# A change to a kernel

A Trainium2 kernel in Tile. Each change is traced through the code before it is run; then its result is given, and at the end why.

## The inputs

From the reference program:

~~~python
D_MODEL = 1024
BATCH = 1
SEQ = 256
DEPTH = 2
CHUNK = 64
SSD_HEAD_DIM = 64
SSD_WIDTH = D_MODEL // 2
SSD_HEADS = SSD_WIDTH // SSD_HEAD_DIM
SSD_GROUPS = 2
SSD_HPG = SSD_HEADS // SSD_GROUPS
SSD_STATE = 64
SSD_CONV = 4
SSD_XBC = SSD_WIDTH + 2 * SSD_GROUPS * SSD_STATE
RWKV_HEAD_DIM = 64
RWKV_WIDTH = D_MODEL // 4
RWKV_HEADS = RWKV_WIDTH // RWKV_HEAD_DIM
RWKV_DECAY_RANK = 32
RWKV_ICLR_RANK = 32
RWKV_GATE_RANK = 64
RWKV_SPLITS = [RWKV_WIDTH, RWKV_WIDTH, RWKV_WIDTH, RWKV_DECAY_RANK, RWKV_ICLR_RANK, RWKV_GATE_RANK]
RWKV_IN = sum(RWKV_SPLITS)
RWKV_GN_EPS = 64e-5
GLA_VALUE_DIM = 64
GLA_WIDTH = D_MODEL // 4
GLA_HEADS = GLA_WIDTH // GLA_VALUE_DIM
GLA_KEY_DIM = GLA_VALUE_DIM // 2
GLA_QK_WIDTH = GLA_HEADS * GLA_KEY_DIM
GLA_GATE_RANK = 16
GLA_GATE_TEMP = 16.0
MIX_WIDTH = SSD_WIDTH + RWKV_WIDTH + GLA_WIDTH
IN_SPLITS = [SSD_WIDTH, SSD_XBC, SSD_HEADS, RWKV_IN, GLA_QK_WIDTH, GLA_QK_WIDTH, GLA_WIDTH, GLA_WIDTH, GLA_GATE_RANK]
N_GROUPS = 4
~~~

The reference program's inputs, by name, type and shape:

~~~text
x: float32 [1, 256, 1024]
ln_in_g: float32 [1024]
ln_in_b: float32 [1024]
w_in: float32 [2, 1024, 2968]
ssd_conv_w: float32 [2, 4, 768]
ssd_conv_b: float32 [2, 768]
ssd_dt_bias: float32 [2, 8]
ssd_a_log: float32 [2, 8]
ssd_d: float32 [2, 8]
ssd_norm_g: float32 [2, 512]
rwkv_mu: float32 [2, 896]
rwkv_w0: float32 [2, 256]
rwkv_w2: float32 [2, 32, 256]
rwkv_a0: float32 [2, 256]
rwkv_a2: float32 [2, 32, 256]
rwkv_g2: float32 [2, 64, 256]
rwkv_k_k: float32 [2, 256]
rwkv_k_a: float32 [2, 256]
rwkv_r_k: float32 [2, 4, 64]
rwkv_ln_g: float32 [2, 256]
rwkv_ln_b: float32 [2, 256]
gla_w_a2: float32 [2, 16, 128]
gla_b_a: float32 [2, 128]
gla_norm_g: float32 [2, 256]
w_out: float32 [2, 1024, 1024]
ln1_g: float32 [2, 1024]
ln1_b: float32 [2, 1024]
moe_w_rg: float32 [2, 1024, 4]
moe_b_rg: float32 [2, 4]
moe_w_re: float32 [2, 1024, 32]
moe_b_re: float32 [2, 32]
moe_w_gate: float32 [2, 32, 1024, 512]
moe_w_up: float32 [2, 32, 1024, 512]
moe_w_down: float32 [2, 32, 512, 1024]
ln2_g: float32 [2, 1024]
ln2_b: float32 [2, 1024]
~~~

## The kernel

This version passes the check below. Parts that the changes do not touch are left out, as marked.

~~~python
import math
from contextlib import ExitStack, nullcontext
import concourse.bass as bass
import concourse.tile as tile
from concourse import mybir
from concourse.bass import ds
from concourse._compat import with_exitstack
F32 = mybir.dt.float32
F32R = mybir.dt.float32r
I32 = mybir.dt.int32
AF = mybir.ActivationFunctionType
OP = mybir.AluOpType
AX = mybir.AxisListType
L, T, D = 2, 256, 1024
N_IN = 2968
# ... lines 16 to 36 stand in the diff
            z1=(256, 256), gk=(2312, 128), gv=(2440, 256))
ORDER = ("r", "v", "bc", "x0", "x1", "gk", "gv", "gg", "z0", "z1")
OUTS = (0, 1, 2, 3)
RA = (0, 0, 1, 1)
XG = (0, 1, 2)
LX = 1
WE = 1
SP = 2
FIRST = "lrq"
FT = "ddds"
Q2 = ("xxxx", "xxxx", "xxxx", "rrrr", "rrrr", "rrrr", "rrrr")
QT = ("rrrr",) * 4
# ... lines 49 to 52 left out
SUBV = 2
# ... lines 54 to 57 left out
for _n, _c in [("cw", 24), ("cb", 6), ("sng", 4), ("mu", 7), ("w0", 2), ("a0", 2), ("kk", 2),
               ("ka", 2), ("rk", 2), ("lng", 2), ("lnb", 2), ("ba", 1), ("gng", 2), ("D", 4),
               ("g1", 8), ("b1", 8), ("gx", 8), ("bx", 8)]:
# ... lines 61 to 76 left out
def hybrid_trunk(ctx, tc, x, w_in, w_sm, pp, sw, rows, w_r, lnv, cst, w_out,
                 w_gate, w_up, w_down, out, dbg=None, stages=None):
    nc = tc.nc
    const = ctx.enter_context(tc.tile_pool(name="const", bufs=1))
    ring = ctx.enter_context(tc.tile_pool(name="ring", bufs=NR))
    hring = ctx.enter_context(tc.tile_pool(name="hring", bufs=NH))
    wk = ctx.enter_context(tc.tile_pool(name="wk", bufs=1))
    sm = ctx.enter_context(tc.tile_pool(name="sm", bufs=SMB))
# ... lines 85 to 96 left out
    def ps(*shape, tag=None):
        t = tag or cur[0]
        t = "r" if t == "x" else t
        return shaped(psp.tile([128, 512], F32, tag="ps_" + t, name="ps", bufs=PB[t]), shape)
    def w512(*shape, name="w", tag=None):
        t = tag or cur[0]
        return shaped(wk.tile([128, 512], F32, tag="w_" + t, name=name, bufs=WB[t]), shape)
    def w256(*shape, name="w", tag=None):
        t = (tag or cur[0]) + "h"
        return shaped(wk.tile([128, 264], F32, tag="w_" + t, name=name, bufs=WB[t]), shape)
    def quarters(name, tag=None):
        return [[w512(512, name=name, tag=tag) for n in range(2)] for t in range(2)]
    def small(n, name, bufs=None, dt=F32):
        return sm.tile([128, n], dt, tag=name, name=name, bufs=bufs)
    mm = nc.tensor.matmul
# ... lines 112 to 117 left out
    def act(out, in_, func, **kw):
        i = nc.scalar.activation(out, in_, func, **kw)
        if func in tabs:
            chain_t(i)
        return i
    def tables(name):
        chain_t(nc.scalar.preload_act_table_set(name))
    def after(a, b):
        tc.add_manual_dep(a.ins, b.ins.name, mybir.DependencyInfo(mybir.DependencyClass.NoSync,
                                                                  mybir.DependencyReason.DATA), reason="order")
    V = nc.vector
    G = nc.gpsimd
    flat = lambda a: a.rearrange("p a b -> p (a b)")
# ... lines 131 to 144 left out
    ROWS = const.tile([128, L, 52], F32, name="ROWS")
    nc.sync.dma_start(out=C[:, 0:NC0], in_=cst[:, 0:NC0])
    nc.sync.dma_start(out=P, in_=pp.rearrange("l p n -> p l n"))
    def constants(l, i, k):
# ... lines 149 to 156 left out
        elif i == 2:
# ... lines 158 to 160 left out
            if l == 0:
                nc.sync.dma_start(out=ROWS, in_=bass.AP(tensor=rows.tensor, offset=rows.offset,
                                                        ap=[[0, 128], [52, L], [1, 52]]))
    def c(name, n=None, off=0):
        o = CC[name] + off
        return C[:, o:o + n]
    ident = c("ident", 128)
# ... lines 168 to 173 stand in the diff
        o = PP[name] + i
        return P[:, l, o:o + n]
    SEL = const.tile([64, 8], F32, name="SEL")
    half = {}
    def stats(h, t, n):
        if t not in half:
            half[t] = small(2 * 6, "bst%d" % t).rearrange("p (c s) -> p c s", c=2), set()
        half[t][1].add(n)
        V.bn_stats(out=half[t][0][:, n, :], in_=h[t][n])
    def norm_stats(h, t):
        for n in range(2):
            if t not in half or n not in half[t][1]:
                stats(h, t, n)
        stv = half.pop(t)[0]
        mv = small(2, "bmv%d" % t)
        rs = small(3, "brs%d" % t)
        V.bn_aggr(out=mv, in_=flat(stv))
        V.tensor_scalar(rs[:, 0:1], mv[:, 1:2], 1e-5, None, op0=OP.add)
        G.tensor_tensor(out=rs[:, 1:2], in0=rs[:, 0:1], in1=mhalf, op=OP.pow)
        return mv[:, 0:1], rs[:, 1:2], rs[:, 2:3]
    def normalize(h, dst, t):
        mean, rstd, nm = norm_stats(h, t)
        V.scalar_tensor_tensor(nm, mean, -1.0, rstd, op0=OP.mult, op1=OP.mult)
        V.tensor_scalar(dst[t][0], h[t][0], mean, rstd, op0=OP.subtract, op1=OP.mult)
        act(dst[t][1], h[t][1], AF.Identity, scale=rstd, bias=nm)
    DP = const.tile([128, L, 25], F32, name="DP")
    def setup():
        for l in range(L):
            G.tensor_scalar(DP[:, l, 0:7], p_(l, "mu", 0, 7), -1.0, 1.0, op0=OP.mult, op1=OP.add)
            G.tensor_scalar(DP[:, l, 7:11], p_(l, "w0", 0, 4), 0.5, None, op0=OP.mult)
            G.tensor_scalar(DP[:, l, 11:13], p_(l, "ka", 0, 2), 0.5, None, op0=OP.mult)
            for o, n, k in ((15, "D", 4), (19, "sng", 4), (23, "gng", 2)):
                G.tensor_scalar(DP[:, l, o:o + k], p_(l, n, 0, k), 0.5, None, op0=OP.mult)
            G.tensor_scalar(DP[:, l, 13:15], p_(l, "ka", 0, 2), -0.5, 1.0, op0=OP.mult, op1=OP.add)
    last_x = [None, None]
    rows_gb = []
    def transposed(src, h, g, b, between):
        pt = [ps(2, 256, tag="rrrs"[kq]) for kq in range(4)]
# ... lines 212 to 216 left out
        o, hi, lo = ([w512(2, 256, name=n, tag=t) for kq in range(4)] for n, t in (("xT", "r"), ("xh", "x"), ("xl", "x")))
# ... lines 218 to 246 left out
    def bcast_rows():
# ... lines 248 to 253 left out
        for n in range(2):
            rows_gb.append([w512(512, name="lnv", tag="x") for i in range(2)])
            for i in range(2):
# ... lines 257 to 259 left out
                act(rows_gb[n][i], p, AF.Copy)
    def finish(h, rows):
        for t in range(2):
            mean, rstd, nm = norm_stats(h, t)
            for n in range(2):
                g, b = rows[n]
                o = w512(512, name="h")
                if t == 0 and n == 1:
                    V.scalar_tensor_tensor(nm, mean, -1.0, rstd, op0=OP.mult, op1=OP.mult)
                    act(o, h[t][n], AF.Identity, scale=rstd, bias=nm)
                    G.tensor_tensor(out=o, in0=o, in1=g, op=OP.mult)
                    G.tensor_tensor(out=o, in0=o, in1=b, op=OP.add)
                else:
# ... lines 273 to 280 stand in the diff
        n = w.shape[1:]
        hi = shaped(hring.tile([128, 1024], F32, tag="wh", name="whi"), n)
        i = act(hi.bitcast(F32R), w, AF.Copy)
        if last[0] is not None:
            after(i, last[0])
        last[0] = i
        nsub[0] += 1
        if eng is None:
            eng = G if nsub[0] % SUBV == 0 else V
        lo = shaped(hring.tile([128, 1024], F32, tag="wh", name="wlo"), n)
        eng.tensor_tensor(out=lo.bitcast(F32R), in0=w, in1=hi, op=OP.subtract)
        return hi.bitcast(F32R), lo.bitcast(F32R)
    def mm3(out, lhs, rhs, start, stop):
        mm(out, lhsT=lhs[0], rhs=rhs[0], start=start, stop=False)
        mm(out, lhsT=lhs[0], rhs=rhs[1], start=False, stop=False)
        mm(out, lhsT=lhs[1], rhs=rhs[0], start=False, stop=stop)
    def load_in(l, c0, n):
        v = slot()[:, 0:8 * n]
# ... lines 299 to 301 left out
    def blocks(l):
        r = []
        for ep in range(NE // 2):
            es = (2 * ep, 2 * ep + 1)
            r.append([w[l, e, i * 512:(i + 1) * 512, :] for w in (w_gate, w_up) for i in range(2) for e in es])
# ... lines 307 to 332 stand in the diff
        def __init__(self, l):
            self.w, self.wp, self.k = {}, {}, {}
# ... lines 335 to 342 stand in the diff
                nc.sync.dma_start(out=v, in_=w_out[l, i * 256:(i + 1) * 256, :].rearrange("(k p) c -> p k c", p=128))
                self.w[i] = v
            self.order = [(n, m) for n in self.w for m in range(1 if n == "gk" else 2)]
        def ahead(self, n, eng=None):
            while self.order and len(self.wp) < n:
                n_, m = self.order.pop(0)
                w = self.w[n_]
                self.wp[n_, m] = split(w[:, m] if isinstance(n_, int) else w[:, m * 4:(m + 1) * 4] if n_ == "gv"
                                       else w[:, :, m * 128:(m + 1) * 128], eng)
        def parts(self, nm, m):
            while (nm, m) not in self.wp:
                self.ahead(len(self.wp) + 1)
            r = self.wp.pop((nm, m))
            self.ahead(NA)
            return r
    def mixer(l, h, xT, gi, W):
# ... lines 359 to 364 left out
        at = {}
# ... lines 366 to 393 left out
        units = [(u, hs) for u in range(8) for hs in HS]
        def rwkv():
# ... lines 396 to 411 left out
            kk_ = w512(8, 64, name="kraw")
# ... lines 413 to 418 left out
            pw, pa, pg = ps(2, 256), ps(2, 256), ps(2, 256)
# ... lines 420 to 434 left out
            sq = w512(8, 64, name="sq")
# ... lines 436 to 442 left out
            ecw = w512(8, 64, name="ecw")
# ... lines 444 to 446 left out
            rn = w512(8, 64, name="rn")
# ... lines 448 to 456 left out
            AR = [w512(4, 2, 64, name="AR") for g in range(2)]
            bh = w512(8, 64, name="bh")
            V.tensor_tensor(out=bh, in0=kn, in1=ath.rearrange("p q (c t) -> p (q c) t", c=4), op=OP.mult)
            V.tensor_tensor(out=bh, in0=bh, in1=en, op=OP.mult)
            for g in range(2):
                us = slice(4 * g, 4 * g + 4)
# ... lines 463 to 466 left out
            aT = w512(8, 64, name="aT")
            Tm = w512(8, 64, name="Tm")
            TT = w512(8, 64, name="TT")
            X = w512(8, 64, name="X")
            rm0 = c("rmask", 64)[:, None, :].to_broadcast([128, 8, 64])
            lev = lambda s: W.k[1][:, None, 64 * s:64 * s + 64].to_broadcast([128, 8, 64])
            idb = id64[:, None, :].to_broadcast([128, 8, 64])
            lev1b = lev1T[:, None, :].to_broadcast([128, 8, 64])
            pb = ps(8, 64)
            for u, hs in units:
                mm(pb[hs, u, :], lhsT=AR[u // 4][hs, u % 4, 0, :], rhs=bh[hs, u, :])
            V.tensor_tensor(out=X, in0=pb, in1=lev(0), op=OP.mult)
            V.tensor_tensor(out=Tm, in0=X, in1=idb, op=OP.add)
            yield 1.6, 0
            pb = ps(8, 64)
            for u, hs in units:
                mm(pb[hs, u, :], lhsT=bh[hs, u, :], rhs=AR[u // 4][hs, u % 4, 0, :])
            V.tensor_tensor(out=aT, in0=pb, in1=rm0, op=OP.mult)
            V.tensor_tensor(out=TT, in0=aT, in1=lev1b, op=OP.mult)
            V.tensor_tensor(out=TT, in0=TT, in1=idb, op=OP.add)
            yield 1.6, 2
            kp = w512(8, 64, name="kp")
# ... lines 489 to 513 stand in the diff
                pb = ps(8, 64)
                for g in range(2):
                    V.tensor_tensor(out=AR[g][:, :, 1, :], in0=rr[:, 4 * g:4 * g + 4], in1=ecw[:, 4 * g:4 * g + 4],
                                    op=OP.mult)
# ... lines 518 to 548 stand in the diff
                                           op0=OP.mult, op1=OP.mult)
                pbn = ps(8, 64)
                mm(pbn, lhsT=blk, rhs=rkk)
                V.tensor_tensor(out=vv, in0=pbn, in1=vv, op=OP.mult)
                lg = w512(8, 64, name="lg")
                for q in range(2):
                    V.tensor_scalar(q2(lg)[:, q], gr[:, q], p_(l, "lng", q), None, op0=OP.mult)
                    V.scalar_tensor_tensor(gr[:, q], q2(vv)[:, q], p_(l, "lnb", q), gr[:, q], op0=OP.add, op1=OP.mult)
                sh["lg"], sh["bg"] = lg, gr
# ... lines 558 to 609 stand in the diff
                sn = small(128, "sn", bufs=2).rearrange("p (q t) -> p q t", q=2)
                for q in range(2):
                    u = q * 4 + cc
                    for hs in HS:
                        mm(p[hs, q, :], lhsT=M0[hs, u, :], rhs=S[cc][hs, q, :])
                    V.scalar_tensor_tensor(sn[:, q], S[cc][:, q], ecw[:, u, 63:64], N[:, u, :], op0=OP.mult, op1=OP.add)
# ... lines 616 to 642 stand in the diff
            yield 0.9, 2
            sh["o2"] = gr
        def small_proj():
            pd = ps(256)
            for k in (0, 4):
                for j in range(2):
                    for g in range(4):
                        mm(pd[32 * g:32 * g + 32], lhsT=W.k["wsm"][:, k + g], rhs=xT[k + g][j].bitcast(F32),
# ... lines 651 to 655 left out
        def conv(p, j0):
            a = w512(2, 256, name="cv")
            for m in range(2):
                w = lambda k: p_(l, "cw", (j0 + m) * 4 + k)
                act(a[:, m], p[:, m], AF.Identity, scale=w(3), bias=p_(l, "cb", j0 + m))
# ... lines 661 to 700 left out
        def prep():
            pt = ps(2, 8)
# ... lines 703 to 730 left out
            pc, pr = ps(2, 8), ps(256)
# ... lines 732 to 758 left out
            for hd in range(4):
                hs = slice(hd * 32, hd * 32 + 32)
# ... lines 761 to 769 left out
        def ssd():
# ... lines 771 to 796 left out
            for i in range(4):
# ... lines 798 to 811 left out
                if i % 2 == 0:
                    py = ps(2, 256)
# ... lines 814 to 822 left out
        def ssd_out(g):
# ... lines 824 to 832 left out
            rn = w256(256, name="rn")
# ... lines 834 to 840 left out
        def linear():
# ... lines 842 to 874 left out
            sq = w512(2, 256, name="sq")
# ... lines 876 to 878 left out
        def linear_out():
            yield from need("D", "sq")
            yg, sq = sh["yg"], sh["sq"]
            p = ps(2, 256)
            mm(flat(p), lhsT=blk, rhs=flat(sq))
            rn = w512(2, 256, name="rn")
# ... lines 885 to 893 left out
        def out_proj(a, n0):
# ... lines 895 to 900 left out
            hi, lo = w512(2, 256, name="yh"), w512(2, 256, name="yl")
# ... lines 902 to 943 left out
        while streams:
# ... lines 945 to 958 left out
            if d is None:
# ... lines 960 to 964 left out
            q[3] = clock[0] + LS * d[1]
        cur[0] = "x"
        return [h[0], F[1]]
    def moe(l, src, early, WR):
        pl = [ps(36, tag="r") for t in range(2)]
        h, zT = quarters("h"), [[], []]
        g1, b1 = p_(l, "g1", 0, 8), p_(l, "b1", 0, 8)
        def turn(t):
            pT = [ps(4, 128, tag="sr"[n]) for n in range(2)]
            for n in range(2):
                for k in range(4):
                    nc.tensor.transpose(pT[n][:, k], h[t][n][:, k * 128:(k + 1) * 128], ident)
            return pT
        def logits(t, n, p):
            a = w512(4, 128, name="zT", tag=ZT)
            for k in range(4):
                g, b = g1[:, 4 * n + k:4 * n + k + 1], b1[:, 4 * n + k:4 * n + k + 1]
                if n:
                    V.tensor_scalar(a[:, k], p[:, k], g, b, op0=OP.mult, op1=OP.add)
                else:
                    act(a[:, k], p[:, k], AF.Identity, scale=g, bias=b)
                i = mm(pl[t], lhsT=a[:, k], rhs=WR[:, 4 * n + k, :], start=(n + k == 0), stop=(n * k == 3))
            zT[t].append(a)
            return i
        normalize(src, h, 0)
        pT = turn(0)
        logits(0, 0, pT[0])
        normalize(src, h, 1)
        logits(0, 1, pT[1])
        pT = turn(1)
        for n in range(2):
            last_l = logits(1, n, pT[n])
        lgG = small(8, "lgG").rearrange("p (t g) -> p t g", t=2)
        lgE = small(64, "lgE").rearrange("p (u e) -> p u e", e=8)
        for t in range(2):
            V.tensor_tensor(out=lgG[:, t], in0=pl[t][:, 0:4], in1=ROWS[:, l, 16:20], op=OP.add)
            V.tensor_tensor(out=lgE[:, 4 * t:4 * t + 4].rearrange("p u e -> p (u e)"), in0=pl[t][:, 4:36],
                            in1=ROWS[:, l, 20:52], op=OP.add)
        zh, zl = quarters("z", ZZ), quarters("z", ZZ)
        for t in range(2):
            for n in range(2):
                act(zh[t][n].bitcast(F32R), h[t][n], AF.Copy)
                G.tensor_tensor(out=zl[t][n].bitcast(F32R), in0=h[t][n], in1=zh[t][n], op=OP.subtract)
        zp = [[[a.bitcast(F32R) for a in r] for r in z] for z in (zh, zl)]
        def first_max(v, u, n, off, nm):
            run = small(u * n, nm + "r").rearrange("p (u n) -> p u n", u=u)
            V.tensor_tensor_scan(flat(run), c("big", u * n, off), flat(v), -3e38, op0=OP.min, op1=OP.max)
            yield
            top = small(u * (n + 1), nm + "t").rearrange("p (u n) -> p u n", u=u)
            G.memset(top[:, :, 0:1], 0.0)
            V.tensor_tensor(out=top[:, :, 1:n + 1], in0=run, in1=run[:, :, n - 1:n].to_broadcast([128, u, n]), op=OP.is_equal)
            yield
            oh = small(u * n, nm + "o").rearrange("p (u n) -> p u n", u=u)
            V.tensor_tensor(out=oh, in0=top[:, :, 1:n + 1], in1=top[:, :, 0:n], op=OP.subtract)
            return run[:, :, n - 1], oh
        def group():
            gm, og = yield from first_max(lgG, 2, 4, 64, "g")
            ge = small(8, "ge").rearrange("p (t n) -> p t n", t=2)
            V.tensor_tensor(out=ge, in0=lgG, in1=gm[:, :, None].to_broadcast([128, 2, 4]), op=OP.subtract)
# ... lines 1024 to 1033 left out
        def experts():
            m1, o1 = yield from first_max(lgE, 8, 8, 0, "e")
# ... lines 1036 to 1041 left out
        while any(r is None for r in res):
# ... lines 1043 to 1048 left out
        (og, gww), (m1, o1, m2, o2) = res
        ou = og.rearrange("p t g -> p (t g)")[:, :, None].to_broadcast([128, 8, 8])
        SE = small(64, "SE").rearrange("p (u e) -> p u e", e=8)
        V.tensor_tensor(out=SE, in0=o1, in1=o2, op=OP.add)
        V.tensor_tensor(out=SE, in0=SE, in1=ou, op=OP.mult)
# ... lines 1054 to 1058 left out
        RM = small(64, "RM").rearrange("p (t n) -> p t n", t=2)
        V.scalar_tensor_tensor(RM.rearrange("p t n -> p (t n)"), pr, 1.0, SE, op0=OP.add, op1=OP.mult)
        def gates():
            q = small(8, "qv")
            V.tensor_tensor(out=q, in0=m2, in1=m1, op=OP.subtract)
            act(q, q, AF.Exp)
            w1 = small(8, "w1")
            V.tensor_scalar(w1, q, 1.0, None, op0=OP.add)
            V.reciprocal(out=w1, in_=w1)
            V.tensor_tensor(out=w1, in0=w1, in1=gww.rearrange("p t g -> p (t g)"), op=OP.mult)
            V.tensor_tensor(out=q, in0=w1, in1=q, op=OP.mult)
            V.tensor_tensor(out=o1, in0=o1, in1=w1[:, :, None].to_broadcast([128, 8, 8]), op=OP.mult)
            V.tensor_tensor(out=o2, in0=o2, in1=q[:, :, None].to_broadcast([128, 8, 8]), op=OP.mult)
            GA = small(64, "GA").rearrange("p (u e) -> p u e", e=8)
            V.tensor_tensor(out=GA, in0=o1, in1=o2, op=OP.add)
            pn = ps(32)
            mm(pn, lhsT=ones, rhs=SE[:, 0:32], start=True, stop=False)
            mm(pn, lhsT=ones, rhs=SE[:, 32:64], start=False, stop=True)
            cnt = small(1, "cnt")
            V.tensor_reduce(out=cnt, in_=pn, axis=AX.X, op=OP.max)
            cnti = small(1, "cnti", dt=I32)
            V.tensor_copy(out=cnti, in_=cnt)
            return GA.rearrange("p (t g) e -> p t (g e)", t=2), cnti
        acc = [[ps(512, tag="s" if t * n else "d") for n in range(2)] for t in range(2)]
# ... lines 1083 to 1094 stand in the diff
                for k in range(4):
                    i = mm(acc[t][n][:, k * 128:(k + 1) * 128], lhsT=zT[t][n][:, k], rhs=c("aid", 128), start=(k == 0), stop=False)
                    if RA[2 * t + n]:
                        after(i, last_l)
        def load(n):
            r = []
            for w in range(n):
                v = [early.pop(0) if early else load_rows(next(srcs), next(kinds)) for i in range(4)]
                r.append([[v[j], v[2 + j]] for j in range(2)])
            return r
        def load_last():
            v = [load_rows(next(srcs), next(kinds)) for j in range(2)]
            b = [next(srcs).rearrange("(k p) c -> p k c", p=128) for j in range(2)]
            t = [[None] * 4 for j in range(2)]
            for q in (0, 2, 1, 3):
                for j in range(2):
                    t[j][q] = w512(512, name="wq", tag="r")
                    nc.sync.dma_start(out=t[j][q], in_=b[j][:, q // 2, q % 2 * 512:q % 2 * 512 + 512])
            return [[v[j], t[j]] for j in range(2)]
        xg, ohf, GA, cnti = [], None, None, None
        def gather(ep):
            nonlocal xg, ohf
            ohf = w512(2, 4, 64, name="oh", tag="d")
            oh = ohf.bitcast(F32R)
            for t in range(2):
                V.tensor_tensor(out=oh[:, t], in0=iota,
                                in1=RM[:, t, 2 * ep:2 * ep + 4, None].to_broadcast([128, 4, 64]), op=OP.is_equal)
            xg = []
            for kq in range(4):
                p = ps(2, 256, tag="rs"[kq % 2])
                for i in range(2):
                    k = kq * 2 + i
                    for t in range(2):
                        for a in range(2):
                            mm(p[:, i, :], lhsT=zp[a][t][k // 4][:, (k % 4) * 128:(k % 4 + 1) * 128],
                               rhs=oh[:, t].rearrange("p a b -> p (a b)"), start=(t + a == 0), stop=(t + a == 2))
                a = w512(2, 256, name="xg", tag="d")
                for i in range(2):
                    k = kq * 2 + i
                    if kq % 2:
                        act(a[:, i], p[:, i], AF.Identity, scale=g1[:, k:k + 1], bias=b1[:, k:k + 1])
                    else:
                        V.tensor_scalar(a[:, i], p[:, i], g1[:, k:k + 1], b1[:, k:k + 1], op0=OP.mult, op1=OP.add)
                xg.append(a)
        def up(ep, Wg, Wu):
# ... lines 1140 to 1160 left out
            pt = ps(4, 128)
# ... lines 1162 to 1166 left out
        def down(ep, Wd, hT, gT, gs):
            last = ep == NE // 2 - 1
            py = [None, None]
# ... lines 1170 to 1188 left out
        held = None
        for ep in range(NE // 2):
# ... lines 1191 to 1200 left out
            if ep == 0:
                GA, cnti = gates()
# ... lines 1203 to 1210 left out
    def overflow(l, zp, hs, RM, GA, cnti):
        v = nc.values_load(cnti[0:1, 0:1], min_val=0, max_val=T)
        with tc.If(v > CAP):
# ... lines 1214 to 1219 left out
            with tc.For_i(0, NE, 1) as e:
                for base in (64, 128, 192):
                    nb = 64
                    oh = w512(2, nb, name="soh", tag="d")
# ... lines 1224 to 1227 left out
                        V.tensor_scalar(oh[:, t], c("iota", 64), rs_[:, t:t + 1], None, op0=OP.is_equal)
# ... lines 1229 to 1240 left out
                    xg = w512(8, nb, name="sxg", tag="d")
                    for k in range(8):
                        V.tensor_scalar(xg[:, k], p[:, k], p_(l, "g1", k), p_(l, "b1", k), op0=OP.mult, op1=OP.add)
# ... lines 1244 to 1254 left out
                    pt = ps(4, nb)
# ... lines 1256 to 1259 left out
                    for n in range(2):
                        py = ps(512)
# ... lines 1262 to 1273 left out
                for a in (rov, gov):
                    tmp = small(62, "stmp").rearrange("p (t n) -> p t n", t=2)
                    V.tensor_copy(out=tmp, in_=a[:, :, 1:32])
                    V.tensor_copy(out=a[:, :, 0:31], in_=tmp)
            for t in range(2):
                stats(hs, t, 0)
    src, h, gi, W = xin, xin, 0, Weights(0)
    def between():
        if l > 0:
            W.ahead(WE, V)
    for l in range(L):
        xT = transposed(src, h, p_(l, "gx", 0, 8), p_(l, "bx", 0, 8), between)
        if l == 0:
            setup()
        last[0] = last_x[LX]
        F = mixer(l, h, xT, gi, W)
        if stages == "mixer":
# ... lines 1291 to 1297 stand in the diff
            W = Weights(l + 1)
            src, h, gi = acc, quarters("h"), 4 + 4 * l
    if stages is None:
        finish(acc, rows_gb)
# ... lines 1302 to 1359 left out
_ORDER = ["x", "w_in", "w_sm", "pp", "sw", "rows", "w_r", "lnv", "cst", "w_out", "w_gate", "w_up", "w_down"]
def kernel(**inputs):
# ... lines 1362 to 1367 left out
    args = [nc.dram_tensor(f"in_{n}_dram", arrays[n].shape, _mybir.dt.from_np(arrays[n].dtype),
                           kind="ExternalInput").ap() for n in _ORDER]
# ... lines 1370 to 1374 left out
~~~

## The check

Each version is built for the chip and then run in the instruction-level simulator with its race detector on. The run must end, and the outputs must be finite and agree with the reference within bounds. A version can fail by a data race, a semaphore race, a deadlock, NaN or inf, wrong values, a read of memory that it has not written, or a refusal by the build. The simulator fills memory that was never written with NaN and refuses most reads of bytes that still belong to an earlier tile. Tile gives a tile its slot at its first write; tiles of one tag take their slots in the order in which the code first writes them, while other ready work may be reordered; a deadlock over slots is found when the kernel is built.

## Change 1, to the kernel above

~~~diff
--- before.py
+++ after.py
@@ -16,21 +16,20 @@
 NE, FF = 32, 512
 CAP = 64
 NR = 5
-NM = 0
-AT = 3
 NH = 10
 PB = dict(r=3, d=3, s=2)
 WB = dict(x=13, r=27, d=9, s=7, sh=4)
 PRI = ("r", "side", "s", "g", "d")
-LS = 1.5
+LS = 2.0
 GO = 0
 CAP_R = 2.5
 KW = 1.0
 DL = 2.0
 NA = 3
 GR = 2
-PRE = ("xxxx", "xxxx", "rrrr", "rrrr", "rrrr")
-QUADS = ("rrrd", "ddds", "dsss", "xxxx", "xxxx", "rrrr", "rrrr", "rrrr")
+KINDS = ("xxxx", "xxxx", "rrrr", "rrrr", "rrrr", "R", "R", "R", "R", "R", "H", "H", "H", "H", "H",
+         "rrrd", "ddds", "dsss", "xxxx", "xxxx", "rrrr", "rrrr", "rrrr")
+ISSUE = (5, 6, 0, 1, 7, 2, 3, 4, 8, 15, 9, 10, 11, 12, 13, 14, 16, 18, 20, 19, 21, 22, 17)
 ZT = "r"
 ZZ = "r"
 COLS = dict(r=(1288, 256), v=(1800, 256), bc=(1024, 256), x0=(512, 256), x1=(768, 256), gg=(2696, 256), z0=(0, 256),
@@ -168,6 +167,7 @@
     ones = c("ones", 128)
     strict = c("strict", 128)
     blk = c("blk", 128)
+    cen = c("cen", 128)
     eps_kk, eps_gn, eps_rms, eps_ln, one_c, mhalf = (c("eps", 1, i) for i in range(6))
     HS = [slice(0, 64), slice(64, 128)]
     def p_(l, name, i=0, n=1):
@@ -273,8 +273,8 @@
                     V.scalar_tensor_tensor(o, h[t][n], mean, g, op0=OP.subtract, op1=OP.mult)
                     V.scalar_tensor_tensor(o, o, rstd, b, op0=OP.mult, op1=OP.add)
                 nc.sync.dma_start(out=out[0, t * 128:(t + 1) * 128, n * 512:(n + 1) * 512], in_=o)
-    def slot(tag="w", bufs=NR):
-        return ring.tile([128, 2048], F32, tag=tag, name="wslot", bufs=bufs)
+    def slot():
+        return ring.tile([128, 2048], F32, tag="w", name="wslot")
     nsub = [0]
     last = [None]
     def split(w, eng=None):
@@ -307,26 +307,33 @@
             r.append([w_down[l, e, i * 256:(i + 1) * 256, :] for i in range(2) for e in es])
         r[-3], r[-2] = r[-2], r[-3]
         return [b for g in r for b in g]
+    order = [None]
+    def fetch(out, in_):
+        i = nc.sync.dma_start(out=out, in_=in_)
+        if order[0]:
+            if order[0] is not True:
+                after(i, order[0])
+            order[0] = i
     def load_rows(src, kind):
         k, n = src.shape[0] // 128, src.shape[1]
         src = src.rearrange("(k p) c -> p k c", p=128)
-        if kind in "RM":
-            v = (slot() if kind == "R" else slot("wm", NM)).rearrange("p (k c) -> p k c", k=k)
-            nc.sync.dma_start(out=v, in_=src)
+        if kind == "R":
+            v = slot().rearrange("p (k c) -> p k c", k=k)
+            fetch(v, src)
             v = v.rearrange("p k c -> p (k c)")
             return [v[:, j * 512:(j + 1) * 512] for j in range(4)]
         if kind == "H":
             r = []
             for i in range(2):
                 v = hring.tile([128, 1024], F32, tag="wh", name="whalf")
-                nc.sync.dma_start(out=v.rearrange("p (k c) -> p k c", k=k // 2), in_=src[:, i * k // 2:(i + 1) * k // 2])
+                fetch(v.rearrange("p (k c) -> p k c", k=k // 2), src[:, i * k // 2:(i + 1) * k // 2])
                 r += [v[:, 0:512], v[:, 512:1024]]
             return r
         r = []
         for j in range(4):
             v = w512(512, name="wq", tag=kind[j])
             a, b = divmod(j * 512, n)
-            nc.sync.dma_start(out=v, in_=src[:, a, b:b + 512])
+            fetch(v, src[:, a, b:b + 512])
             r.append(v)
         return r
     class Weights:
@@ -335,8 +342,6 @@
             for i, (n, o, k) in enumerate([("lrq", 2056, 256), ("k", 1544, 256)] + [(n, *COLS[n]) for n in ORDER]):
                 v, k = load_in(l, o, k)
                 self.w[n] = v.rearrange("p (k c) -> p k c", k=8)
-                if i == AT - 1:
-                    self.early = [load_rows(b, "M") for b in blocks(l)[:NM]]
                 constants(l, i, self.k)
             for i in OUTS:
                 v = slot().rearrange("p (k c) -> p k c", k=2)
@@ -489,25 +494,19 @@
             V.tensor_tensor(out=kp, in0=kk_, in1=f.rearrange("p q (c t) -> p (q c) t", c=4), op=OP.mult)
             kh = w512(8, 64, name="kh")
             V.tensor_tensor(out=kh, in0=kp, in1=en, op=OP.mult)
-            BR = [w512(4, 2, 64, name="BR") for g in range(2)]
-            KR = [w512(4, 2, 64, name="KR") for g in range(2)]
-            rmask = c("rmask", 128)[:, None, :].to_broadcast([128, 4, 128])
-            rm1 = c("rmask", 64, 64)[:, None, :].to_broadcast([128, 4, 64])
-            def tok(src, dst, eng):
+            RB = [[w512(4, 2, 64, name="RB") for g in range(2)] for j in range(2)]
+            PV = [w512(8, 64, name="PV") for j in range(2)]
+            KR = w512(8, 64, name="KR")
+            AZ = [w512(4, 2, 64, name="AZ") for g in range(2)]
+            bc4 = lambda a, hs: a[hs][:, None, :].to_broadcast([64, 4, 64])
+            rm1 = c("rmask", 64, 64)
+            eend = ecw[:, :, 63:64].to_broadcast([128, 8, 64])
+            def side():
                 p = ps(8, 64)
                 for u, hs in units:
-                    mm(p[hs, u, :], lhsT=src(u)[hs], rhs=ident[hs, hs])
+                    mm(p[hs, u, :], lhsT=AR[u // 4][hs, u % 4, 0, :], rhs=ident[hs, hs])
                 for g in range(2):
-                    if eng:
-                        act(dst(g), p[:, 4 * g:4 * g + 4], AF.Copy)
-                    else:
-                        V.tensor_copy(out=dst(g), in_=p[:, 4 * g:4 * g + 4])
-            AZ = [w512(4, 2, 64, name="AZ") for g in range(2)]
-            Kt = w512(8, 64, name="Kt")
-            Vt = w512(8, 64, name="Vt")
-            eend = ecw[:, :, 63:64].to_broadcast([128, 8, 64])
-            def side():
-                tok(lambda u: AR[u // 4][:, u % 4, 0, :], lambda g: AZ[g][:, :, 0, :], 1)
+                    act(AZ[g][:, :, 0, :], p[:, 4 * g:4 * g + 4], AF.Copy)
                 yield 1.6, 0
                 yield from need("rr")
                 rr = sh["rr"]
@@ -518,31 +517,48 @@
                 for u, hs in units:
                     mm(pb[hs, u, :], lhsT=bh[hs, u, :], rhs=AR[u // 4][hs, u % 4, 1, :])
                 for g in range(2):
-                    V.tensor_tensor(out=BR[g][:, :, 1, :], in0=pb[:, 4 * g:4 * g + 4], in1=rm1, op=OP.mult)
+                    for j, hs in enumerate(HS):
+                        V.tensor_tensor(out=RB[j][g][hs, :, 1, :], in0=pb[hs, 4 * g:4 * g + 4], in1=bc4(rm1, hs), op=OP.mult)
                 G.tensor_tensor(out=bh, in0=bh, in1=eend, op=OP.mult)
                 yield 1.6, 1
                 for g in range(2):
-                    pk = ps(4, 128)
+                    us = slice(4 * g, 4 * g + 4)
+                    pk = ps(4, 2, 64)
                     for i in range(4):
-                        for hs in HS:
-                            mm(pk[hs, i, :], lhsT=kh[hs, g * 4 + i, :], rhs=flat(AR[g][hs, i]))
-                    V.tensor_tensor(out=KR[g].rearrange("p a b c -> p a (b c)"), in0=pk, in1=rmask, op=OP.mult)
+                        for j, hs in enumerate(HS):
+                            mm(flat(pk[HS[1 - j], i]), lhsT=kh[hs, g * 4 + i, :], rhs=flat(AR[g][hs, i]))
+                    V.tensor_tensor(out=KR[:, us], in0=pk[:, :, 0, :], in1=rm0[:, us], op=OP.mult)
+                    for j, hs in enumerate(HS):
+                        ht = HS[1 - j]
+                        V.tensor_tensor(out=RB[j][g][ht, :, 1, :], in0=pk[ht, :, 1, :], in1=bc4(rm1, ht), op=OP.mult)
                 G.tensor_tensor(out=kh, in0=kh, in1=eend, op=OP.mult)
                 yield 4, 1.5
-                tok(lambda u: bh[:, u, :], lambda g: BR[g][:, :, 0, :], 1)
-                yield 1.6, 0
                 yield from need("vv")
                 vv = sh["vv"]
-                tok(lambda u: vv[:, u, :], lambda g: Vt[:, 4 * g:4 * g + 4], 1)
+                p = ps(8, 64)
+                for u in range(8):
+                    for j, hs in enumerate(HS):
+                        mm(p[HS[1 - j], u, :], lhsT=vv[hs, u, :], rhs=cen[hs, hs])
+                for j in range(2):
+                    act(PV[j][HS[1 - j]], p[HS[1 - j]], AF.Copy)
                 yield 1.6, 1.2
                 p = ps(8, 64)
-                for u, hs in units:
-                    mm(p[hs, u, :], lhsT=KR[u // 4][hs, u % 4, 0, :], rhs=Vt[hs, u, :])
+                for u in range(8):
+                    for j, hs in enumerate(HS):
+                        ht = HS[1 - j]
+                        mm(p[hs, u, :], lhsT=KR[ht, u, :], rhs=PV[j][ht, u, :])
                 for g in range(2):
                     act(AZ[g][:, :, 1, :], p[:, 4 * g:4 * g + 4], AF.Copy)
                 yield 1.6, 1
-                tok(lambda u: kh[:, u, :], lambda g: Kt[:, 4 * g:4 * g + 4], 1)
-                yield 1.6, 1
+                for g in range(2):
+                    pt = [ps(4, 64) for j in range(2)]
+                    for i in range(4):
+                        for a, b in ((bh, 0), (kh, 1)):
+                            for j, hs in enumerate(HS):
+                                mm(pt[j][HS[(j + b) % 2], i, :], lhsT=a[hs, g * 4 + i, :], rhs=ident[hs, hs])
+                    for j in range(2):
+                        act(RB[j][g][:, :, 0, :], pt[j], AF.Copy)
+                    yield 1.6, 1
                 rkk = w512(8, 64, name="rkk")
                 for q in range(2):
                     V.scalar_tensor_tensor(q2(rkk)[:, q], q2(rr)[:, q], p_(l, "rk", q), q2(kp)[:, q],
@@ -558,52 +574,70 @@
                 yield 0.9, 2
                 sh["side"] = True
             streams.append(["side", "r", side(), clock[0]])
-            for s in range(1, 6):
+            for s in range(1, 5):
                 X = w512(8, 64, name="X")
                 p = ps(8, 64)
                 for u, hs in units:
                     mm(p[hs, u, :], lhsT=aT[hs, u, :], rhs=Tm[hs, u, :])
                 V.tensor_tensor(out=X, in0=p, in1=lev(s), op=OP.mult)
                 yield 1.6, 1
-                if s < 5:
-                    p1 = ps(8, 64)
-                    for u, hs in units:
-                        mm(p1[hs, u, :], lhsT=TT[hs, u, :], rhs=X[hs, u, :])
-                    V.tensor_tensor(out=Tm, in0=p1, in1=Tm, op=OP.add)
-                    yield 1.6, 0
+                p1 = ps(8, 64)
+                for u, hs in units:
+                    mm(p1[hs, u, :], lhsT=TT[hs, u, :], rhs=X[hs, u, :])
+                V.tensor_tensor(out=Tm, in0=p1, in1=Tm, op=OP.add)
+                yield 1.6, 0
                 p2 = ps(8, 64)
                 for u, hs in units:
                     mm(p2[hs, u, :], lhsT=X[hs, u, :], rhs=TT[hs, u, :])
                 V.tensor_tensor(out=TT, in0=p2, in1=TT, op=OP.add)
                 yield 1.6, 1
+            lo, hi = ([slice(b, b + 32) for b in o] for o in ((0, 64), (32, 96)))
+            X = w512(8, 64, name="X")
+            p = ps(8, 64)
+            for u in range(8):
+                for j in range(2):
+                    mm(p[hi[j], u, 0:32], lhsT=aT[lo[j], u, 32:64], rhs=Tm[lo[j], u, 0:32])
+            for j in range(2):
+                V.tensor_copy(out=X[hi[j], :, 0:32], in_=p[hi[j], :, 0:32])
+            yield 0.8, 1
+            p = ps(8, 64)
+            for u in range(8):
+                for j in range(2):
+                    mm(p[lo[j], u, 0:32], lhsT=X[hi[j], u, 0:32], rhs=TT[hi[j], u, 32:64])
+            for j in range(2):
+                V.tensor_copy(out=TT[lo[j], :, 32:64], in_=p[lo[j], :, 0:32])
+            yield 0.8, 1
             yield from need("side")
-            PQ = [w512(4, 2, 64, name="PQ") for g in range(2)]
+            PQ = w512(8, 64, name="PQ")
             for g in range(2):
-                p = ps(4, 128)
+                us = slice(4 * g, 4 * g + 4)
+                p = ps(4, 2, 64)
                 for i in range(4):
                     for hs in HS:
-                        mm(p[hs, i, :], lhsT=TT[hs, g * 4 + i, :], rhs=flat(AZ[g][hs, i]))
-                act(PQ[g].rearrange("p a b c -> p a (b c)"), p, AF.Copy)
+                        mm(flat(p[hs, i]), lhsT=TT[hs, g * 4 + i, :], rhs=flat(AZ[g][hs, i]))
+                copy = V.tensor_copy if g == 0 else lambda out, in_: act(out, in_, AF.Copy)
+                copy(out=PQ[:, us], in_=p[:, :, 0, :])
+                for j, hs in enumerate(HS):
+                    copy(out=PV[j][hs, us], in_=p[hs, :, 1, :])
             yield 2.3, 0.8
             GT = w512(8, 64, name="GT")
             M0 = w512(8, 64, name="M0")
             for g in range(2):
                 p = ps(4, 2, 64)
                 for i in range(4):
-                    for hs in HS:
-                        mm(flat(p[hs, i]), lhsT=PQ[g][hs, i, 0, :], rhs=flat(BR[g][hs, i]))
+                    for j, hs in enumerate(HS):
+                        mm(flat(p[hs, i]), lhsT=PQ[hs, g * 4 + i, :], rhs=flat(RB[j][g][hs, i]))
                 us = slice(4 * g, 4 * g + 4)
                 V.tensor_tensor(out=GT[:, us], in0=p[:, :, 1, :], in1=AR[g][:, :, 1, :], op=OP.add)
                 act(M0[:, us], p[:, :, 0, :], AF.Copy)
             yield 2.3, 0
             p = ps(8, 64)
-            for u, hs in units:
-                g, i = u // 4, u % 4
-                mm(p[hs, u, :], lhsT=BR[g][hs, i, 0, :], rhs=PQ[g][hs, i, 1, :], start=True, stop=False)
-                mm(p[hs, u, :], lhsT=Kt[hs, u, :], rhs=Vt[hs, u, :], start=False, stop=True)
+            for u in range(8):
+                for j, hs in enumerate(HS):
+                    mm(p[hs, u, :], lhsT=RB[j][u // 4][:, u % 4, 0, :], rhs=PV[j][:, u, :])
             N = w512(8, 64, name="N")
             act(N, p, AF.Copy)
-            yield 3.2, 1
+            yield 1.6, 1
             S = [None, N.rearrange("p (q c) t -> p q c t", q=2)[:, :, 0, :]]
             for cc in (1, 2):
                 p = ps(2, 64)
@@ -616,27 +650,24 @@
                 V.tensor_tensor(out=sn, in0=p, in1=sn, op=OP.add)
                 S.append(sn)
                 yield 0.5, 1
-            p = ps(8, 64)
-            for u, hs in units:
+            py = ps(8, 64)
+            for u in range(8):
                 g, cc = u // 4, u % 4
-                mm(p[hs, u, :], lhsT=PQ[g][hs, cc, 1, :], rhs=BR[g][hs, cc, 1, :], start=True, stop=False)
-                mm(p[hs, u, :], lhsT=Vt[hs, u, :], rhs=KR[g][hs, cc, 1, :], start=False, stop=(cc == 0))
-                if cc:
-                    mm(p[hs, u, :], lhsT=S[cc][hs, g, :], rhs=GT[hs, u, :], start=False, stop=True)
-            y = w512(8, 64, name="y")
-            act(y, p, AF.Copy)
-            yield 4.5, 0.8
-            pc = ps(8, 64)
-            mm(pc, lhsT=c("cen", 128), rhs=y)
+                for j, hs in enumerate(HS):
+                    mm(py[hs, u, :], lhsT=PV[j][:, u, :], rhs=RB[j][g][:, cc, 1, :], start=True, stop=(cc == 0))
+                for j, hs in enumerate(HS):
+                    if cc:
+                        mm(py[hs, u, :], lhsT=S[cc][hs, g, :], rhs=GT[hs, u, :], start=False, stop=True)
             sq = w512(8, 64, name="sq")
-            act(sq, pc, AF.Square)
-            yield 0.9, 0.8
+            act(sq, py, AF.Square)
+            yield 2.8, 0.8
             p = ps(8, 64)
             mm(p, lhsT=blk, rhs=sq)
             rn = w512(8, 64, name="rn")
             act(rn, p, AF.Ln, scale=1.0 / 64, bias=eps_gn)
             act(rn, rn, AF.Exp, scale=-0.5)
-            V.tensor_tensor(out=y, in0=pc, in1=rn, op=OP.mult)
+            y = w512(8, 64, name="y")
+            V.tensor_tensor(out=y, in0=py, in1=rn, op=OP.mult)
             V.tensor_tensor(out=y, in0=y, in1=sh["lg"], op=OP.mult)
             V.tensor_tensor(out=gr, in0=q2(y), in1=sh["bg"], op=OP.add)
             dump("yr", gr)
@@ -1083,12 +1114,12 @@
         iota = c("iota", 64)[:, None, :].to_broadcast([128, 4, 64])
         srcs = iter(blocks(l)[len(early):])
         nb = 6 * NE - len(early)
-        kinds = ["R"] * NR + ["H"] * (NH // 2) + list(QUADS)
+        kinds = []
         rest = ["H"] * (NH // 2) + list(Q2)
         tail = ((["H"] * (NH // 2) + list(QT)) * 2)[:TAIL - 2] if l + 1 < L else []
         nb -= 2
         while len(kinds) < nb - len(tail):
-            kinds += ["M"] * NM + ["R"] * NR + rest
+            kinds += ["R"] * NR + rest
         kinds = iter(kinds[:nb - len(tail)] + tail)
         for t in range(2):
             for n in range(2):
@@ -1291,7 +1322,10 @@
             break
         WR = w512(8, 36, name="WR", tag="x")
         nc.sync.dma_start(out=WR, in_=w_r[l].rearrange("(k p) c -> p k c", p=128))
-        early = W.early + [load_rows(b, k) for b, k in zip(blocks(l)[NM:], PRE)]
+        early, order[0] = [None] * len(KINDS), True
+        for i in ISSUE:
+            early[i] = load_rows(blocks(l)[i], KINDS[i])
+        order[0] = None
         acc, zp, RM, GA, cnti = moe(l, F, early, WR)
         overflow(l, zp, acc, RM, GA, cnti)
         if l + 1 < L:
~~~

### Trace

1. The diff, hunk by hunk.
 - Constants: `NM`, `AT`, `PRE` and `QUADS` go; `LS` becomes 2.0; `KINDS` (23 entries) and `ISSUE` arrive. `WB = dict(x=13, r=27, d=9, s=7, sh=4)`, `NR = 5`, `NH = 10` are kept.
 - `cen` becomes a named constant AP.
 - `slot()` loses its parameters; ring tag "w", 5 slots.
 - `fetch` chains DMAs by `after` while `order[0]` is set; `load_rows` uses it for kinds R, H and quads. `Weights` loses `early`.
 - `side`: `RB` (4 tiles), `PV` (2), `KR` (1) replace `BR`, `KR`, `Kt`, `Vt`; new PSUM halves.
 - Doubling loop runs s=1..4, plus a 32-block last level. `PQ`, `M0`, `N`, `py` and centring are rewritten.
 - `kinds` in `moe` starts empty.
 - Before `moe`, all 23 blocks are loaded in `ISSUE` order.

2. The swapped halves. `mm(flat(pk[HS[1 - j], i]), lhsT=kh[hs, ...])` puts head j's K product in the other half. The B product goes to `RB[j][g][hs, :, 1, :]`, the K product to `RB[j][g][ht, :, 1, :]`. For j=0: B at 0-63, K at 64-127; for j=1 reversed. `pt[j][HS[(j + b) % 2], i, :]` puts bh (b=0) in hs and kh (b=1) in ht, so index 0 has the same layout. `PV[j][HS[1 - j]]` receives V and `PV[j][hs, us]` the solved part. Each head's 128-row contraction therefore sums B·P + K·V as the two removed matmuls did. Every half is written before `lhsT=PV[j][:, u, :]`.

3. Does `z` pair the right head? `mm(p[hs, u, :], lhsT=KR[ht, u, :], rhs=PV[j][ht, u, :])`: both operands are head j, held in ht, and the output is in hs, where `AZ` wants it. Pairing agrees.

4. PSUM rules. Could different row tiles hit one bank × quadrant? In `pk`, row tile 0 writes only 64-127 and row tile 64 only 0-63. `pt[j]` is written only from row half j. In `py`, a 128-row matmul with `start=True` comes first, then the 64-row `S[cc]` matmul with `start=False`; the next u clears bits only of finished columns, and heads sit in different quadrants. The Trainium skill gives `first_mm` as clearing bits, not data, over bank × quadrants written, so finished columns keep their values. The full-row and half-row tiles share row groups, and matmuls complete in program order. Closed.

5. Last level. `lo` = 0-31, 64-95; `hi` = 32-63, 96-127. After s=4, Tm and TT are block diagonal in blocks of 32. First product: A21·T11, from `aT[lo, u, 32:64]` and `Tm[lo, u, 0:32]`, in the hi rows. Second: X^T·TT22, written to `TT[lo, :, 32:64]`, which was zero, so a copy equals the old add. Sign: `rm0` also masks K against the same `AR` with no other sign, so the levels above 0 carry a plain +1. X is read only at `[hi, u, 0:32]`, exactly the part written. Starts at 32 and 96 are legal tile positions. No loss found.

6. Centring. The old `pc` was cen^T·y. Now `rhs=cen[hs, hs]` with `lhsT=vv` gives V^T·cen, and z, P, N, S and y are all linear in it. The bonus uses `in0=pbn, in1=vv`, still uncentred, added after the norm as before. `sq` and `y` read `py` directly. Same values.

7. Tile counts inside `side`. Could "r" overrun its 27 slots? `side` holds more than before at the V stage: RB 4, KR 1, AZ 2, PV 2 with bh and kh live, 11 against at most 9. Other visible live tiles: gr, ecw, AR 2, aT, Tm, TT, X, kp = 9. That is 20. The left-out lines may hold more, so this stays open but gives no finding.

8. `ISSUE`: 5, 6, 0, 1, 7, 2, 3, 4, 8, 15, 9, 10, 11, 12, 13, 14, 16, 18, 20, 19, 21, 22, 17. All of 0..22 appear once, 23 entries, so no `None` remains in `early`. Kinds: 0-1 `xxxx`, 2-4 `rrrr`, 5-9 R (5 slots of 5), 10-14 H (10 of 10), 15 `rrrd`, 16 `ddds`, 17 `dsss`, 18-19 `xxxx`, 20-22 `rrrr`.
 - "x": 16 tiles. "r": 12 + 3 + 12 = 27. "d": 1 + 3 + 1 = 5. "s": 1 + 3 = 4.

9. Who frees these tiles? They are gate, up and down weights; `early.pop(0)` in `load` hands them to `up` and `down`. Those need `xg`, from `gather`, which reads `zp` (`zh`, `zl`) and `RM`. All of that is in `moe`, called after the `for i in ISSUE` loop.

10. Tag "x" by hand. `WR = w512(8, 36, name="WR", tag="x")` takes 1. Blocks 0 and 1 take 8: 9 held. Block 18 takes 4: 13 of 13. Block 19 needs 4 more. `WR` is last read by the `logits` matmuls, which need `zT`, made from `h`. `moe` makes `h` by `quarters("h")` with `cur[0] = "x"`, so `h` is tag "x", written after block 19 in code order. Tiles of one tag are first written in that order, so `h[0][0]` stands behind block 19, and block 19 stands behind tiles that only readers downstream of `h` release. That is a cycle. Any mixer tile still in "x" makes it tighter.
 In the old code only 0 and 1 of the x quads preceded `moe`: 1 + 8 + 4 of `h` = 13, an exact fit.

11. Tag "r", independently. The 27 early tiles fill all 27 slots once the mixer's are gone. Then `a = w512(4, 128, name="zT", tag=ZT)` with `ZT = "r"` needs one, as do 8 of `quarters("z", ZZ)`. None is free until `up` or `down` has read weights, and both depend on `zT`/`z`. Old: 12 + 4 + 8 = 24, then the 3 of `rrrd` = 27, again exact. So the printed sizes match the old placement and not the new one.

12. Could reordering rescue it? Other ready work may move, but not first writes within one tag. The `fetch` chain (`after(i, order[0])`) only fixes the order further: a stalled 19 also holds 21, 22 and 17. `early` is consumed only in `moe`, and no printed line moves a release before the loop. Left-out lines in the ep loop can only come after `h`.

13. Weighing. The rewritten mixer algebra holds where printed; its riskiest new access, the full 128-row read of `PV[j]` in `N`, is closed by `copy(out=PV[j][hs, us], ...)` and the earlier `act(PV[j][HS[1 - j]], ...)`. The prefetch is the fault: 17 "x" tiles for 13 slots before `h`, and 27 of 27 "r" slots held before `zT`. Both form slot cycles on every schedule that keeps tag order. The forecast is a deadlock found when the kernel is built.

Verdict before the run: it deadlocks (chance of passing: 17 in 100).

### Result

The version deadlocked.

~~~text
DeadlockException: Deadlock detected!
Tile gt_7816 (needed by I-7817, InstMemset from kernel.py::1045) is waiting for a slot of tag 'gt' (without tag= or offset=, a tile's tag is its name) of pool 'sm' (bufs=1); all of that tag's slots are held by gt_2324.
Tile et_7819 (needed by I-7820, InstMemset from kernel.py::1045) is waiting for a slot of tag 'et' (without tag= or offset=, a tile's tag is its name) of pool 'sm' (bufs=1); all of that tag's slots are held by et_2327.
Tile ft_7836 (needed by I-7837, InstMemset from kernel.py::1045) is waiting for a slot of tag 'ft' (without tag= or offset=, a tile's tag is its name) of pool 'sm' (bufs=1); all of that tag's slots are held by ft_2344.
Tile wq_2170 (needed by I-2171, InstDMACopy from kernel.py::312) is waiting for a slot of tag 'w_x' of pool 'wk' (bufs=13); all of that tag's slots are held by WR_2078, h_73, h_74, wq_2084, wq_2086, wq_2088, wq_2090, wq_2092, wq_2094, wq_2096, wq_2098, wq_2166, wq_2168.
Tile wslot_2538 (needed by I-2539, InstDMACopy from kernel.py::312) is waiting for a slot of tag 'w' of pool 'ring' (bufs=5); all of that tag's slots are held by wslot_2080, wslot_2082, wslot_2100, wslot_2126, wslot_2136.
Tile whalf_2636 (needed by I-2637, InstDMACopy from kernel.py::312) is waiting for a slot of tag 'wh' of pool 'hring' (bufs=10); all of that tag's slots are held by whalf_2138, whalf_2140, whalf_2142, whalf_2144, whalf_2146, whalf_2148, whalf_2150, whalf_2152, whalf_2154, whalf_2156.
If the tiles on a line above must be live at the same time, raise bufs= for their tag or give some of them another tag.
  line 1405, in kernel: with _tile.TileContext(nc) as tc:
~~~

## Trying a fix

Step 10 found it: `wq_2170`, block 18's third tile, waits in `w_x` behind `WR`, eight tiles of blocks 0 and 1, `h_73`, `h_74` and two of block 18, all 13. Blocks 15 to 22 must be issued inside `moe`, which also cures step 11's `r` cycle.

~~~diff
--- before.py
+++ after.py
@@ -30,5 +30,5 @@
 KINDS = ("xxxx", "xxxx", "rrrr", "rrrr", "rrrr", "R", "R", "R", "R", "R", "H", "H", "H", "H", "H",
          "rrrd", "ddds", "dsss", "xxxx", "xxxx", "rrrr", "rrrr", "rrrr")
-ISSUE = (5, 6, 0, 1, 7, 2, 3, 4, 8, 15, 9, 10, 11, 12, 13, 14, 16, 18, 20, 19, 21, 22, 17)
+ISSUE = (5, 6, 0, 1, 7, 2, 3, 4, 8, 9, 10, 11, 12, 13, 14)
 ZT = "r"
 ZZ = "r"
@@ -1115,5 +1115,5 @@
         srcs = iter(blocks(l)[len(early):])
         nb = 6 * NE - len(early)
-        kinds = []
+        kinds = list(KINDS[len(early):])
         rest = ["H"] * (NH // 2) + list(Q2)
         tail = ((["H"] * (NH // 2) + list(QT)) * 2)[:TAIL - 2] if l + 1 < L else []
@@ -1323,5 +1323,5 @@
         WR = w512(8, 36, name="WR", tag="x")
         nc.sync.dma_start(out=WR, in_=w_r[l].rearrange("(k p) c -> p k c", p=128))
-        early, order[0] = [None] * len(KINDS), True
+        early, order[0] = [None] * len(ISSUE), True
         for i in ISSUE:
             early[i] = load_rows(blocks(l)[i], KINDS[i])
~~~

Before `h`, tag x now holds `WR`, `h_73`, `h_74` and eight weight tiles, 11 of 13, so `h[0]` fits and frees two slots for `h[1]`. Tag r holds 12, plus 4 `zT` and 8 `z`, 24 of 27. Ring and half ring fill exactly, and the message names no other user before their next weights. Blocks 15 to 22 return to the old stream. The rewritten mixer's values, never run to the end, are the main remaining risk. Chance of passing: 81 in 100.

The patched version passed the check.

The pass confirms that blocks 0 to 14 fit before `moe`, and that the rewritten mixer agrees with the reference; the patched version was not run on a chip. The patch cures the fault. It gives up the early issue of blocks 15 to 22 and their place in the `fetch` chain. "Blocks 15 to 22 must be issued inside `moe`" is too strong: the stop came at block 18.

## Why change 1 failed

The rule comes from the check's text: tiles of one tag get their slots in the code order of their first writes. A load placed before `moe` therefore cannot give way to `h`, whose readers free the slots. Before the change the loads from block 5 on were issued in `load`, inside `moe`, and stood behind the first writes of `h`.

On a chip. The build stops while the instructions are being ordered, so no program exists and nothing reaches a chip.

The trace in hindsight. The forecast was right, for the right cause. Step 10 decided it, with steps 9 and 12.
 - Step 10, "Block 18 takes 4: 13 of 13": false. `h_73` and `h_74` also hold slots, so 11 were taken and block 18 got two. The stall is there, not at block 19.
 - Step 10, "1 + 8 + 4 of `h` = 13, an exact fit": it omits the same two. The old order fitted likely because their slots are freed for the second half of `h`.
 - Step 12, "a stalled 19 also holds 21, 22 and 17": the stalled block is 18, which holds 20 and 19 too.
 - Step 13, "17 "x" tiles for 13 slots": with `h_73` and `h_74` it is 19.

Step 11's "r" cycle is not in the message: 15 "r" prefetch tiles precede block 18 in `ISSUE`, so the build stopped before it could show. No run tested it alone; the patched version loads blocks 20 to 22 inside `moe`. Its pass bears out steps 2 to 6 and closes step 7's open count of "r" tiles in the mixer, whose code the patch does not touch.

To carry over. When a prefetch is moved or lengthened ahead of a stage, count per tag every tile already live, inputs carried from the previous stage included, and check that the loads only that stage can free, issued ahead of the stage's own first writes in that tag, leave slots for those writes.
